# A change to a kernel

A Trainium2 kernel in raw Bass. Each change is traced through the code before it is run; then its result is given, and at the end why.

## The inputs

From the reference program:

~~~python
D_MODEL = 1024
BATCH = 1
SEQ = 512
DEPTH = 1
HEAD_DIM = 64
DIFF_HEADS = 4
DIFF_V_DIM = 2 * HEAD_DIM
DSA_HEADS = 4
DSA_LATENT = 128
DSA_V_DIM = 64
IDX_HEADS = 8
IDX_DIM = 32
DSA_TOPK_MAX = 256
MOBA_HEADS = 4
MOBA_BLOCK = 256
MOBA_TOPK_MAX = 3
N_BUCKETS = 32
MAX_DISTANCE = 128
N_BIAS_HEADS = DIFF_HEADS + DSA_HEADS + MOBA_HEADS
D_FF = 4 * D_MODEL
Q_BLOCK = 128
MOBA_Q_CHUNK = 32
EPS = 1e-6
A_Q = DIFF_HEADS * 2 * HEAD_DIM
A_K = DIFF_HEADS * 2 * HEAD_DIM
A_V = DIFF_HEADS * DIFF_V_DIM
B_Q = DSA_HEADS * DSA_LATENT
B_KV = DSA_LATENT
B_IQ = IDX_HEADS * IDX_DIM
B_IK = IDX_DIM
B_IW = IDX_HEADS
C_QKV = MOBA_HEADS * HEAD_DIM
G_COLS = 3 * D_MODEL
SPLIT_SIZES = (A_Q, A_K, A_V, B_Q, B_KV, B_IQ, B_IK, B_IW, C_QKV, C_QKV, C_QKV, G_COLS)
IN_COLS = A_Q + A_K + A_V + B_Q + B_KV + B_IQ + B_IK + B_IW + 3 * C_QKV + G_COLS
DEPTH_2 = 2
DEEPNORM_ALPHA = (2 * DEPTH_2) ** 0.25
DEEPNORM_BETA = (8 * DEPTH_2) ** -0.25
LN_EPS = 1e-5
CONV_CH = D_MODEL
def setup_inputs(seed=0):
    out = dict(first_inputs(seed))
    for name, value in second_inputs(seed + 1).items():
        if name != "x":
            out[name + "_2"] = value
    return out
def setup_inputs(seed=0):
    import zlib
    import numpy as np
    out = dict(_drawn_inputs(seed))
    spreads = {}
    factors = {'norm_mix': 4.771,
     'gate_b': 8.0,
     'diff_subln': 7.499,
     'dsa_kv_norm': 8.0,
     'norm_mlp': 3.163,
     'even_conv_b_2': 8.0,
     'even_conv_ln_g_2': 8.0,
     'even_conv_ln_b_2': 8.0,
     'even_ssm_conv_b_2': 8.0,
     'even_d_skip_2': 8.0,
     'even_ssm_norm_g_2': 8.0,
     'odd_head_norm_g_2': 8.0}
    for name, (base, spread) in spreads.items():
        noise = np.random.default_rng([zlib.crc32(name.encode()), seed]).standard_normal(out[name].shape)
        drawn = base * np.exp(spread * noise) if base else spread * noise
        out[name] = __import__('jax').numpy.asarray(drawn.astype(out[name].dtype))
    for name, factor in factors.items():
        out[name] = (out[name] * factor).astype(out[name].dtype)
    return out
~~~

## The kernel

This version passes the check below. Parts that the changes do not touch are left out, as marked.

~~~python
import math
from contextlib import ExitStack
import numpy as np
import concourse.bass as bass
from concourse import mybir
F32 = mybir.dt.float32
F32R = mybir.dt.float32r
ALU = mybir.AluOpType
ACT = mybir.ActivationFunctionType
AX = mybir.AxisListType
P = 128
D = 1024
S = 512
KC = D // P
NT = S // P
NEG = -1.0e30
TAKEN = -3.0e38
HEADS = 4
DH = 64
IDX_HEADS = 8
IDX_DIM = 32
BUCKETS = 32
TOPK = min(256, S // 4)
FF = 4 * D
FC = FF // P
LAM_INIT = 0.8 - 0.6 * math.exp(0.0)
COL_AQ, COL_AK, COL_AV, COL_BQ = 0, 512, 1024, 1536
COL_BKV = 2048
COL_IQ = COL_BKV + 128
COL_IK = COL_IQ + 256
COL_IW = COL_IK + 32
COL_CQ = COL_IW + 8
COL_CK = COL_CQ + 256
COL_CV = COL_CK + 256
COL_G = COL_CV + 256
ALPHA = 4 ** 0.25
CONV_W = 31
SSM_CONV = 4
SSM_HEADS = 16
XBC = D + 2 * 2 * 128
XBC_C = XBC // P
EV_VAL, EV_GATE, EV_Z, EV_XBC, EV_DT = 0, D, 2 * D, 3 * D, 3 * D + XBC
GLA_HEADS = 4
GLA_C = 64
OD_Q, OD_K, OD_V, OD_G, OD_LOW = 0, 512, 1024, 2048, 3072
GLA_RANK = 16
MEM = 256
WC = 128
RAW_SLOTS = 5
HIGH_SLOTS = 3
SPLIT_AHEAD = HIGH_SLOTS - 1
ARENA = 25728
HALF = S // 2
# ... lines 54 to 60 stand in the diff
XBC_ORDER = (0, 1, 2, 3, 8, 10, 4, 5, 6, 7, 9, 11)
XBC_FIRST = 10
def t5_bucket(n):
    n = np.maximum(n, 0)
    nf = np.maximum(n, 1).astype(np.float32)
    half = BUCKETS // 2
    large = half + (np.log(nf / np.float32(half)) / np.float32(math.log(128 / half)) * np.float32(half)).astype(np.int32)
    return np.where(n < half, n, np.minimum(large, BUCKETS - 1))
def shape_constants():
    i = np.arange(P)
    ident = np.eye(P, dtype=np.float32)
    upper = (i[:, None] <= i[None, :]).astype(np.float32)
    seg_mask = np.where(i[:, None] <= i[None, :], 0.0, NEG).astype(np.float32)
    again = np.tile((np.arange(S) % GLA_C != 0).astype(np.float32), (P, 1))
    causal = np.zeros((P, S), np.float32)
    causal[:, S - P:] = np.where(i[:, None] >= i[None, :], 0.0, NEG)
    square = np.concatenate([ident, upper, seg_mask, again, causal, ident[::-1]], axis=1)
    width = 640
    dist = (S - 1) - np.arange(width)
    onehot = np.zeros((BUCKETS + 1, width), np.float32)
    bucket = t5_bucket(dist)
    for m in range(width):
        onehot[bucket[m], m] = 1.0
    onehot[BUCKETS] = np.where(dist < 0, NEG, 0.0)
    return np.ascontiguousarray(square), onehot
class Progress:
    def __init__(self, sem, name, known):
        self.sem, self.name, self.known = sem, name, known
        self.count, self.marks = 0, {}
    def up(self, *mark, by=1):
        self.count += by
        if mark:
            self.marks[mark] = self.count
        return by
    def at(self, *mark):
        return 1 if self.known is None else self.known[mark]
class Once:
    def __init__(self, e):
        self.e, self.seen = e, {}
    def wait_ge(self, progress, *mark):
        value = mark[0] if isinstance(mark[0], int) else progress.at(*mark)
        if value > self.seen.get(progress.name, 0):
            self.seen[progress.name] = value
            self.e.wait_ge(progress.sem, value)
class Ring:
    def __init__(self, name, bufs, rings, after=None):
        self.bufs, self.after, self.known = bufs, after, rings.known and rings.known[name]
        self.place, self.freed, self.n = {}, {}, 0
        self.holds, self.out, self.before = [None] * len(bufs), set(), {}
        self.progress = rings.progress
        rings.made[name] = self
    def until(self, i):
        if self.holds[i] is None:
            return self.after.ended(i) if self.after else (self.progress["pe"], 0)
        if self.known is None:
            return self.progress["pe"], 1
        name, count = self.known["freed"][self.holds[i]]
        return self.progress[name], count
    def ended(self, i):
        if self.known is None:
            return self.progress["pe"], 1
        key = self.known["holds"][i]
        if key is None:
            return self.after.ended(i) if self.after else (self.progress["pe"], 0)
        name, count = self.known["freed"][key]
        return self.progress[name], count
    def hold(self, i, *key):
        progress, count = self.until(i)
        self.before[key] = progress.name, count
        self.holds[i], self.place[key] = key, i
        self.out.add(i)
    def held(self, *key):
        if self.known is None:
            return self.progress["pe"], 1
        name, count = self.known["before"][key]
        return self.progress[name], count
    def back(self, i):
# ... lines 138 to 146 left out
    def of(self, *key):
        return self.bufs[0 if self.known is None else self.known["place"][key]]
    def free(self, progress, *key):
        self.freed[key] = progress.name, progress.count
# ... lines 151 to 155 left out
class Unit:
    def __init__(self, name, m, dram, x="X", tokens=S, split=True, first=True, final=True, pair=False, out=None,
# ... lines 158 to 161 left out
        self.kc, self.cols = dram[0].shape[0] // P, sum(d.shape[1] for d in dram)
# ... lines 163 to 169 left out
def in_parts(name, parts, groups):
    return [Unit(name, m, [w[:, m * P:(m + 1) * P]], x, first=p == 0, final=p == len(parts) - 1, out=(name, m),
                 apart=group == groups[-1])
            for group in groups for p, (w, x) in enumerate(parts) for m in group]
def plan(A):
# ... lines 175 to 177 left out
    plans = {"mod": [Unit("mod", 2 * k + h, [A["ada_w"][0][k * P:(k + 1) * P, h * D:(h + 1) * D]], split=False)
# ... lines 179 to 198 left out
    for i in range(6):
        plans["index", i] = [next(fill), next(rest)]
# ... lines 201 to 220 left out
    def mlp(stage, w1, w2, x):
        plans[stage, "ff1"] = after_norm((stage, "ff1"), columns_of(("ff1", stage), w1, 0, FF, x))
        parts = [(w2[i * D:(i + 1) * D, :], ("f", stage, i)) for i in range(4)]
        before_norm((stage, "ff2"), in_parts(("ff2", stage), parts, (range(4), range(4, KC - TAIL), range(KC - TAIL, KC))))
# ... lines 225 to 293 left out
    for name, us in plans.items():
        if name[-1] == "lead":
            first = every.index(us[0])
# ... lines 297 to 299 left out
    for j, u in enumerate(plans["mod"][:len(ADA_PLACES)]):
# ... lines 301 to 315 left out
    plans["project parts"] = [project[:2]] + [[u] for u in project[2:]]
    return plans, every, by_name
def program(nc, A, out, schedule):
    ctx = ExitStack()
    with ctx:
# ... lines 321 to 386 left out
        lin = Ring("lin", banks[0:4], rings)
# ... lines 388 to 392 left out
        before = None
# ... lines 394 to 411 left out
        for n, names in enumerate(pack_lists):
            at = 0
            for name, rows in names:
                col[name] = (n, at, rows)
                at += rows
# ... lines 417 to 474 left out
        ws_index = Ring("ws index", ws_bufs, rings, after=ws_diff)
        ws_rows = Ring("ws rows", ws_bufs, rings, after=ws_index)
        of_ada = lambda u: "pe" if u.m >= ADA_LATE else "dve"
        mods = plans["mod"]
# ... lines 479 to 560 left out
        DEEPNORM = {("out", 1): (1, 0), ("xo", 0): (1, 1), ("ff2", 1): (1, 2),
                    ("out", 2): (2, 0), ("xo", 1): (2, 1), ("ff2", 2): (2, 2)}
        stage_of = lambda u: RESIDUAL.get(u.name) or DEEPNORM[u.name]
        BLOCK_NORMS = tuple(DEEPNORM.values())
        def half_place(u, half):
            if u.apart:
                return lin if half == 0 or u.m == KC - 1 else att4, (*u.out, half), slice(0, HALF)
            return lin, u.out, HALVES[half]
        BEFORE = {(1, 1): (1, 0), (1, 2): (1, 1), (2, 0): (1, 2), (2, 1): (2, 0), (2, 2): (2, 1)}
        NORMED = {(1, 0): "X5", (1, 1): "X6", (1, 2): "X7", (2, 0): "X9", (2, 1): "X10"}
        acc_s, acc_q = stat[:, 0, :], stat[:, 1, :]
        squares_of = lambda st: conv_q if st == "conv" else acc_q
        conv_bank = [banks[3], banks[7]]
        mean, msq, rstd = (stat[:, j, :] for j in range(3))
        def unit_mark(name, m):
            return "unit", unit_of[name, m].n
        def splits_of():
            to, done = {}, -1
            for u in units:
                ahead = sum(v.split for v in units[u.n + 1:done + 1])
                while done < min(u.n + RAW_SLOTS - 1, len(units) - 1) and (done < u.n or ahead < SPLIT_AHEAD):
                    done += 1
                    ahead += done > u.n and units[done].split
                to[u.n] = done
            for name, us in plans.items():
                if name[-1] == "lead":
                    for u, v in zip(units[us[0].n - TAIL:us[0].n], us):
                        to[u.n] = v.n
                    to[us[0].n] = us[-1].n + 1
                    to[us[1].n], to[us[2].n] = us[-1].n + 2, us[-1].n + 2
            return to
        split_to = splits_of()
        taps = [(0, t) for t in range(1, CONV_W)]
        for m in range(1, KC):
            ahead = 6 if m % 2 else 28
            at = (m - 1) * (CONV_W - 1) + ahead
            taps[at:] = [v for t in range(1, CONV_W) for v in ([(m - 1, t + ahead)] if t + ahead < CONV_W else []) + [(m, t)]]
        tap_slots = {("gv", "lead"): 6} | {("gv", i): 8 for i in range(14)} | {("xbc", m): 3 for m in XBC_ORDER[:8]}
        tap_slots |= {("scan", st): 3 for st in STEPS}
        out_items = plans["y lead"] + plans["y out"]
        tap_slots |= {("y out", i): 0 if isinstance(u, Step) else 3 if u.name != "yout" else 2 if i < 3 else 5
                      for i, u in enumerate(out_items)}
        tap_slots["conv wait",] = (CONV_W - 1) * KC - sum(tap_slots.values())
        slot_taps, conv_ends, taps_done = {}, {}, 0
        for slot, n in tap_slots.items():
            slot_taps[slot] = taps[taps_done:taps_done + n]
            conv_ends[slot] = [m for m, t in slot_taps[slot] if t == CONV_W - 1]
            taps_done += n
        assert sorted(v for ts in slot_taps.values() for v in ts) == [(m, t) for m in range(KC) for t in range(1, CONV_W)]
        def chunk_of(u, k):
            if isinstance(u.x, str):
                if u.x[0] == "X":
                    return XH[:, k, :], XL[:, k, :]
                if u.x == "ya":
                    return bias_r[:, k, :], aq_r[:, k, :]
                if u.x == "yc":
                    return bias_r[:, 8 + k, :], cq_r[:, k, :]
                if u.x == "yb":
                    return bias_r[:, 4 + k, :], ob_r[:, k, :]
                return y_high[:, k, :], y_low[:, k, :]
            if u.x[0] == "f":
                m = u.x[2] * KC + k
                return ffn_high(m), ffn_low[:, m, :]
            return (mem_high[:, k, :], mem_low[:, k, :]) if u.x[0] == "mem" else (out_high[:, k, :], out_low[:, k, :])
        def sync_program(e):
            w = Once(e)
            e.dma_start(xin, A["x"][0].rearrange("(t p) n -> p t n", p=P)).then_inc(d_x.sem, d_x.up("x", by=16))
            w.wait_ge(pool, "packs zero")
            for name, _ in pack_lists[0]:
                n, at, rows = col[name]
                e.dma_start(packs[at:at + rows, n, :], pack_rows(name)).then_inc(d_pack[n].sem, d_pack[n].up("all", by=16))
            e.dma_start(lamb[0:BUCKETS, 0:12], A["rel_bias"]).then_inc(d_table.sem, d_table.up("table", by=16))
            e.dma_start(onehot, A["c_onehot"]).then_inc(d_onehot.sem, d_onehot.up("onehot", by=16))
            for u in units:
                if u.raw == RAW_SLOTS:
                    w.wait_ge(pe, "unit", u.room.n)
# ... lines 637 to 643 stand in the diff
                        w.wait_ge(pe, "unit", old.n)
                c = 0
                for d in u.dram:
                    dst = chunks(raw_slots[u.raw][0], u.kc, u.cols)[:, :, c:c + d.shape[1]]
                    e.dma_start(dst, d.rearrange("(k p) n -> p k n", p=P)).then_inc(
                        d_raw[u.raw].sem, d_raw[u.raw].up("unit", u.n, by=16))
                    c += d.shape[1]
            for t in range(NT):
                for half in range(2):
                    w.wait_ge(act if half else dve, "out", t, half)
                    e.dma_start(out[0, t * P:(t + 1) * P, half * 512:(half + 1) * 512],
                                ot[:, t, half * 512:(half + 1) * 512]).then_inc(d_out.sem, d_out.up("all", by=16))
            w.wait_ge(d_out, "all")
            w.wait_ge(d_strip, "strip")
        def tensor_program(e):
            w = Once(e)
            turning = []
            def flush():
                while turning:
                    u = turning.pop(0)
                    g = gate_ring.of("turn", u.name, u.m)
                    b, freed = att_now[0].take("turn", u.name, u.m)
                    w.wait_ge(*freed)
                    w.wait_ge(act, "turned", u.name, u.m)
                    for j in range(u.tokens // P):
                        if u.name == "iw":
                            last = e.matmul(b[:, j * 8:(j + 1) * 8], g[0:8, j * P:(j + 1) * P], ident[0:8, 0:8],
                                            start=True, stop=True)
                        elif u.name == "dt":
                            last = e.transpose(b[:, j * 16:(j + 1) * 16], g[0:16, j * P:(j + 1) * P], ident[0:16, 0:16])
                        else:
                            last = e.transpose(b[:, j * P:(j + 1) * P], g[:, j * P:(j + 1) * P], ident)
                    last.then_inc(pe.sem, pe.up("turn", u.name, u.m))
                    gate_ring.free(pe, "turn", u.name, u.m)
            def bank_of(u):
                if not u.first:
                    return lin.of(*u.out)
                b, freed = lin.take(*u.out)
                w.wait_ge(*freed)
                return b
            def half_bank(u, half):
                ring, key, cols = half_place(u, half)
                if not u.first or half and not u.apart:
                    return ring.of(*key)[:, cols]
                b, freed = ring.take(*key)
                w.wait_ge(*freed)
                return b[:, cols]
            def tail_products(u, half):
                b, hs = half_bank(u, half), HALVES[half]
                hi, lo = chunks(high_flat(u), u.kc, u.cols), chunks(flat(u, 1), u.kc, u.cols)
                if half and not u.apart:
                    w.wait_ge(dve, "h", stage_of(u), u.m, 0)
                for k in range(u.kc):
                    xh, xl = chunk_of(u, k)
                    w.wait_ge(act, "high", u.n)
                    w.wait_ge(act, "xh", u.x, k)
                    e.matmul(b, hi[:, k, :], xh[:, hs], start=u.first and k == 0, stop=False)
                    w.wait_ge(dve, "xl", u.x, k)
                    e.matmul(b, hi[:, k, :], xl[:, hs], start=False, stop=False)
                    w.wait_ge(low_by[u.low], "low", u.n)
                    last = e.matmul(b, lo[:, k, :], xh[:, hs], start=False, stop=u.final and k == u.kc - 1)
                last.then_inc(pe.sem, pe.up(*(("unit", u.n) if half else ("half", u.n))))
            def lead_products(us, half, sums=None, sums_at=4):
                hs = HALVES[half]
                outs = [(lin.of(*u.out) if half else bank_of(u))[:, hs] for u in us]
                for k in range(KC):
                    for u, b in zip(us, outs):
                        hi, lo = chunks(high_flat(u), u.kc, u.cols), chunks(flat(u, 1), u.kc, u.cols)
                        xh, _ = chunk_of(u, k)
                        w.wait_ge(act, "high", u.n)
                        w.wait_ge(act, "xh", u.x, k, half)
                        e.matmul(b, hi[:, k, :], xh[:, hs], start=k == 0, stop=False)
                        w.wait_ge(low_by[u.low], "low", u.n)
                        e.matmul(b, lo[:, k, :], xh[:, hs], start=False, stop=False)
                    if sums and k == sums_at:
                        sums()
# ... lines 720 to 765 left out
            def ada_total(m):
                b, freed = att_now[0].take("ada", m)
                w.wait_ge(*freed)
                w.wait_ge(dve, "ada sum", m)
# ... lines 770 to 781 left out
            def mod_rows(b, i):
                k = MOD_ROWS[i]
                for h in range(2):
                    u = mods[2 * k + h]
                    w.wait_ge(d_raw[u.raw], "unit", u.n)
                    w.wait_ge(dve, "cond")
                    for j in range(KC):
                        at = i * 16 + h * KC + j
                        last = e.matmul(b[:, at:at + 1], flat(u, 0)[:, j * P:(j + 1) * P], cond[:, k, :], start=True, stop=True)
                last.then_inc(pe.sem, pe.up("mod rows", i))
            late_bank = [None]
            def ada_late():
                late_bank[0], freed = att_now[0].take("late")
                w.wait_ge(*freed)
                run("b fill")
            def memory_turn(li, k):
                b, freed = att_now[0].take("mem", li, k)
                w.wait_ge(*freed)
                w.wait_ge(d_mem[li], "mem")
                for kk in range(2):
                    for t in range(2):
                        last = e.transpose(b[:, kk * MEM + t * P:kk * MEM + (t + 1) * P],
                                           mem[:, t, (k + kk) * P:(k + kk + 1) * P], ident)
                last.then_inc(pe.sem, pe.up("mem", li, k))
            def run(stage):
                run_units(plans[stage])
            def run_units(steps):
                steps = list(steps)
                while steps:
                    u = steps.pop(0)
                    if isinstance(u, Step):
                        memory_turn(u.name[1], u.m)
                    elif u.name == "ada" and of_ada(u) == "pe":
                        ada_column(u, late_bank[0][:, u.m:u.m + 1])
                    elif u.name == "ada":
                        if u.m > 16:
                            ada_total(u.m - 1)
                    elif u.apart:
                        for half in range(2):
                            tail_products(u, half)
                    else:
                        group = [u, steps.pop(0)] if u.pair else [u]
                        products(group)
                        for v in group:
                            if v.name in TURNED:
                                flush()
                                turning.append(v)
            def column_sums(st, ring, acc, progress, *mark):
                b, freed = ring.take(*st)
                w.wait_ge(*freed)
                w.wait_ge(progress, *mark)
                e.matmul(b[:, :], ones[:, :], acc, start=True, stop=True).then_inc(pe.sem, pe.up(*st))
            def rms_sums(st, chunks_):
                if chunks_ == 1:
                    column_sums(("q", st), att_now[0], acc_q, act, "sq", st, 0)
                else:
                    column_sums(("q", st), att_now[0], acc_q, dve, "sumq", st, chunks_ - 1)
            def layer_sums(st):
                column_sums(("m", st), att_now[0], acc_s, pool, "sums", st, KC - 1)
                column_sums(("q", st), att_now[0], acc_q, dve, "sumq", st, KC - 1)
            att_now = [att]
            w.wait_ge(d_const, "const")
            w.wait_ge(dve, "ones")
            def turn_pack(n):
                b, freed = att.take("pack", n)
                w.wait_ge(*freed)
                w.wait_ge(pool, "packs zero")
                w.wait_ge(d_pack[n], "all")
                e.transpose(b[:, 0:P], packs[:, n, :], ident).then_inc(pe.sem, pe.up("pack", n))
            turn_pack(0)
            w.wait_ge(d_x, "x")
            for k in range(KC):
                b, freed = att.take("hx", k)
                w.wait_ge(*freed)
                for t in range(NT):
                    last = e.transpose(b[:, t * P:(t + 1) * P], xin[:, t, k * P:(k + 1) * P], ident)
                last.then_inc(pe.sem, pe.up("hx", k))
            for n in range(1, 5):
                turn_pack(n)
# ... lines 861 to 866 stand in the diff
                w.wait_ge(*freed)
                w.wait_ge(d_table, "table")
                w.wait_ge(d_onehot, "onehot")
                w.wait_ge(dve, "table row")
                e.matmul(b[0:12, 0:c1 - c0], table, onehot[:, c0:c1], start=True, stop=True).then_inc(
                    pe.sem, pe.up("strip", c0))
            def flip_over(h):
                b, freed = att.take("flip", h)
# ... lines 875 to 889 stand in the diff
                    flip_over(h)
            flush()
            def scores(key, q, k, qt, *marks):
                b, freed = att_now[0].take("s", *key)
                w.wait_ge(*freed)
                for progress, *mark in marks:
                    w.wait_ge(progress, *mark)
                e.matmul(b[:, 0:(qt + 1) * P], q, k, start=True, stop=True).then_inc(pe.sem, pe.up("s", *key))
            def turn_rows(key, row_ring, row_key, qt, progress):
                row = row_ring.of(*row_key)
                b, freed = att_now[0].take("t", *key)
                w.wait_ge(*freed)
                w.wait_ge(progress, "attn", *key)
                for kt in range(qt + 1):
                    last = e.transpose(b[:, kt * P:(kt + 1) * P], row[:, kt * P:(kt + 1) * P], ident)
                last.then_inc(pe.sem, pe.up("t", *key))
                row_ring.free(pe, *row_key)
            def weigh(key, b, v, first, final):
                w.wait_ge(act, "pt", *key, NT - 1)
                for kt in range(NT):
                    last = e.matmul(b[:, kt * P:S], v(kt), PT[:, kt, kt * P:S], start=first and kt == 0,
                                    stop=final and kt == NT - 1)
                last.then_inc(pe.sem, pe.up("o", *key))
            def diff_out(h):
                b, freed = att.take("o", "a", h)
                w.wait_ge(*freed)
                w.wait_ge(act, "stored", "av", h)
                weigh(("a", h), b, lambda kt: av[:, kt, h * P:(h + 1) * P], True, True)
            for i in range(17):
                if i < 16:
                    h, qt = tiles[i]
                    for m in range(2):
                        rows = slice(DH * m, DH * (m + 1))
                        scores(("a", h, qt, m), aq[rows, h, qt * P:(qt + 1) * P], ak[rows, h, 0:(qt + 1) * P], qt,
                               (act, "aq", h), (act, "ak", h))
                run(("diff", i))
                if i % 4 == 1 and i >= 5:
                    diff_out((i - 5) // 4)
                if i:
                    h, qt = tiles[i - 1]
                    turn_rows(("a", h, qt), ws_diff, ("a", h, qt, 0), qt, dve)
                if i % 4 == 2 and i >= 6:
                    rms_sums(("a", (i - 6) // 4), 1)
                if i == 12:
                    rms_sums("kv", 1)
                if i == 14:
                    b, freed = att.take("kv turn")
                    w.wait_ge(*freed)
                    w.wait_ge(dve, "kvT")
                    for t in range(NT):
                        last = e.transpose(b[:, t * P:(t + 1) * P], kvT[:, t * P:(t + 1) * P], ident)
                    last.then_inc(pe.sem, pe.up("kv turn"))
            flush()
            n = 0
            for qt in range(1, NT):
                for h in range(IDX_HEADS):
                    r = IDX_DIM * (h % 4)
                    scores(("i", h, qt), iq[r:r + IDX_DIM, h // 4, qt * P:(qt + 1) * P], ik[r:r + IDX_DIM, 0:(qt + 1) * P], qt,
                           (act, "iq", 1), (act, "ik", 0))
                    if h % 4 == 3:
                        run(("index", n))
                        if n == 0:
                            diff_out(HEADS - 1)
                        if n == 1:
                            rms_sums(("a", HEADS - 1), 1)
                        n += 1
            att_now[0] = att3
            w.wait_ge(*att.ended(3))
            def block_out(h):
                if h % 2 == 0:
                    _, freed = att_out.take("o", "c", h // 2)
                    w.wait_ge(*freed)
                w.wait_ge(act, "stored", "cv", 1)
                weigh(("c", h), att_out.of("o", "c", h // 2), lambda kt: cv[:, kt, h, :], h % 2 == 0, h % 2 == 1)
            for i in range(17):
                if i < 16:
                    h, qt = tiles[i]
                    rows = slice(DH * (h % 2), DH * (h % 2 + 1))
                    scores(("c", h, qt), cq[rows, h // 2, qt * P:(qt + 1) * P], ck[rows, h // 2, 0:(qt + 1) * P], qt,
# ... lines 969 to 1296 left out
        def scalar_program(e):
# ... lines 1298 to 1412 left out
            def evacuate(u):
# ... lines 1414 to 1457 left out
                elif name == "xbc":
# ... lines 1459 to 1465 left out
                    if m:
                        xbc_half(XBC_ORDER[XBC_ORDER.index(m) - 1])
# ... lines 1468 to 1514 left out
            for n in (1, 2):
                for name, _ in pack_lists[n]:
                    _, at, rows = col[name]
                    e.dma_start(packs[at:at + rows, n, :], pack_rows(name)).then_inc(d_pack[n].sem, d_pack[n].up("all", by=16))
# ... lines 1519 to 1548 left out
            for i, part in enumerate(plans["project parts"]):
# ... lines 1550 to 1590 left out
            for qt in range(1, NT):
                for h in range(IDX_HEADS):
# ... lines 1593 to 1598 left out
                    if h % 4 == 3:
# ... lines 1600 to 1603 left out
                        run(("index", n))
# ... lines 1605 to 1999 left out
        def vector_program(e):
# ... lines 2001 to 2024 left out
            def residual(u, half=None):
# ... lines 2026 to 2031 left out
                if st == "r0":
                    w.wait_ge(dve, "mod", 23)
                    e.scalar_tensor_tensor(out=h, in0=b, scalar=gate(0, m), in1=h, op0=ALU.mult, op1=ALU.add).then_inc(
                        dve.sem, dve.up(*mark))
                elif st == "r1":
                    w.wait_ge(dve, "late mod")
# ... lines 2038 to 2131 left out
            def evacuate(u):
# ... lines 2133 to 2169 left out
                elif name == "xbc":
# ... lines 2171 to 2183 left out
                    if m:
                        xbc_end(XBC_ORDER[XBC_ORDER.index(m) - 1])
# ... lines 2186 to 2197 left out
            def ada_sum(u):
                a, freed = ada_ring.take(u.m)
                wt = chunks(flat(u, 0), KC, P)
                w.wait_ge(*freed)
                w.wait_ge(d_raw[u.raw], "unit", u.n)
                w.wait_ge(dve, "cond")
                for k in range(2):
                    e.tensor_scalar(a[:, k, :], wt[:, k, :], cond[:, k, :], None, ALU.mult).then_inc(dve.sem, dve.up())
                for k in range(2, KC):
                    w.wait_ge(dve, dve.count - 1)
                    e.scalar_tensor_tensor(out=a[:, k % 2, :], in0=wt[:, k, :], scalar=cond[:, k, :], in1=a[:, k % 2, :],
                                           op0=ALU.mult, op1=ALU.add).then_inc(dve.sem, dve.up("ada sum", u.m))
            def ada_total(m):
                b = att_now[0].of("ada", m)
                w.wait_ge(pe, "ada", m)
                e.tensor_tensor(modc[:, m:m + 1], b[:, 0:1], column("ada_b", m), ALU.add).then_inc(dve.sem, dve.up("mod", m))
                att_now[0].free(dve, "ada", m)
            def ada_late():
                m, n = ADA_LATE, 48 - ADA_LATE
                w.wait_ge(pe, *unit_mark("ada", 47))
                e.tensor_tensor(modc[:, m:m + n], att_now[0].of("late")[:, m:m + n], columns("ada_b", m, n), ALU.add).then_inc(
                    dve.sem, dve.up("late mod"))
                att_now[0].free(dve, "late")
            def memory_part(li, k):
                b = att_now[0].of("mem", li, k)
                w.wait_ge(act, "xh", ("mem", li), k)
                e.tensor_tensor(mem_low[:, k:k + 2, :], b[:, :].rearrange("p (a b) -> p a b", a=2),
                                mem_high[:, k:k + 2, :].bitcast(F32), ALU.subtract).then_inc(
                    dve.sem, dve.up("xl", ("mem", li), k))
                dve.marks["xl", ("mem", li), k + 1] = dve.count
                att_now[0].free(dve, "mem", li, k)
            def run_steps(steps):
                steps = list(steps)
                while steps:
                    u = steps.pop(0)
                    if isinstance(u, Step):
                        memory_part(u.name[1], u.m)
                        continue
                    lower_ahead(u.n)
                    if u.name == "ada" and of_ada(u) == "pe":
                        continue
                    if u.name == "ada":
                        if u.m > 16:
                            ada_total(u.m - 1)
                        ada_sum(u)
                    else:
                        evacuate(u)
                        if u.pair:
                            evacuate(steps.pop(0))
            def run(stage):
                run_steps(plans[stage])
            e.memset(ones[:, :], 1.0).then_inc(dve.sem, dve.up())
            e.memset(eps_t[:, 0:1], 1e-6).then_inc(dve.sem, dve.up())
            e.memset(eps_t[:, 1:2], 1e-5).then_inc(dve.sem, dve.up("ones"))
            def turn_pack(n):
                w.wait_ge(pe, "pack", n)
                e.tensor_copy(vec[:, n, :], att.of("pack", n)[:, 0:P]).then_inc(dve.sem, dve.up("vec", n))
                att.free(dve, "pack", n)
            turn_pack(0)
            ct = cond[:, :, 0]
            w.wait_ge(act, "cond tanh")
            e.scalar_tensor_tensor(out=ct, in0=ct, scalar=1.0, in1=columns("c", 0, KC), op0=ALU.add, op1=ALU.mult).then_inc(
                dve.sem, dve.up())
            w.wait_ge(dve, dve.count)
            e.tensor_scalar(ct, ct, 0.5, None, ALU.mult).then_inc(dve.sem, dve.up("cond"))
            e.memset(lamb[BUCKETS:BUCKETS + 1, 0:12], 1.0).then_inc(dve.sem, dve.up("table row"))
            def mod_sum(k):
                for h in range(2):
                    u = mods[2 * k + h]
                    w.wait_ge(d_raw[u.raw], "unit", u.n)
                    w.wait_ge(dve, "cond")
                    if k == 0:
                        e.tensor_scalar(mod_sums[h], flat(u, 0), cond[:, k, :], None, ALU.mult).then_inc(
                            dve.sem, dve.up("mod sum", u.m))
                    else:
                        w.wait_ge(dve, summed[h])
                        e.scalar_tensor_tensor(out=mod_sums[h], in0=flat(u, 0), scalar=cond[:, k, :], in1=mod_sums[h],
# ... lines 2275 to 2289 stand in the diff
            e.tensor_tensor(mod, b[:, 0:16], columns("ada_b", 0, 16), ALU.add).then_inc(dve.sem, dve.up("mod bias"))
            w.wait_ge(dve, "mod bias")
            e.tensor_tensor(mod, b[:, 16:32], mod, ALU.add).then_inc(dve.sem, dve.up("mod part"))
# ... lines 2293 to 2301 stand in the diff
                w.wait_ge(dve, "mod", 39 if i else 15)
                e.scalar_tensor_tensor(out=s, in0=s, scalar=1.0, in1=columns(name, 0, 8), op0=ALU.add, op1=ALU.mult).then_inc(
                    dve.sem, dve.up("gain", i))
            gains(0, "norm_mix")
            def scaled(k):
                o, freed = sq_rings["n0"].take(k)
                w.wait_ge(*freed)
                w.wait_ge(act, "rstd", "mix")
                w.wait_ge(dve, "gain", 0)
                e.scalar_tensor_tensor(out=o, in0=hT[:, k, :], scalar=gain(0, k), in1=stat[:, 0, :],
                                       op0=ALU.mult, op1=ALU.mult).then_inc(dve.sem, dve.up("scaled", 0, k))
            scaled(0)
            for k in range(KC):
                if k < KC - 1:
                    scaled(k + 1)
                w.wait_ge(act, "xh", "X0", k)
                e.scalar_tensor_tensor(out=XL[:, k, :], in0=sq_rings["n0"].of(k), scalar=shift(0, k), in1=XH[:, k, :].bitcast(F32),
                                       op0=ALU.add, op1=ALU.subtract).then_inc(dve.sem, dve.up("xl", "X0", k))
                sq_rings["n0"].free(dve, k)
            w.wait_ge(d_lam, "lam")
            for j in range(2):
                w.wait_ge(dve, dve.count)
                e.tensor_tensor(pr, dl[:, j * 128:j * 128 + 64], dl[:, j * 128 + 64:j * 128 + 128], ALU.mult).then_inc(
                    dve.sem, dve.up())
                w.wait_ge(dve, dve.count)
                e.tensor_reduce(lam[:, j:j + 1], pr, AX.X, ALU.add).then_inc(dve.sem, dve.up("lam sums"))
            w.wait_ge(act, "lam exp")
            e.tensor_tensor(lam[:, 2:3], lam[:, 1:2], lam[:, 0:1], ALU.subtract).then_inc(dve.sem, dve.up())
            w.wait_ge(dve, dve.count)
            e.tensor_scalar(lam[:, 2:3], lam[:, 2:3], -LAM_INIT, None, ALU.add).then_inc(dve.sem, dve.up("lam"))
            e.tensor_scalar(sub_g, column("diff_subln"), 1.0 - LAM_INIT, None, ALU.mult).then_inc(dve.sem, dve.up("sub g"))
            e.tensor_scalar(gbh[:, :], columns("gate_b", 0, 24), 0.5, None, ALU.mult).then_inc(dve.sem, dve.up("gbh"))
            run("project")
            w.wait_ge(act, "flip", 11)
            def rows_begin(ring, key, qt, scale, hb, extra=None):
                n = (qt + 1) * P
                b = att_now[0].of("s", *key)
                row, freed = ring.take(*key)
                st, st_freed = st_ring.take(*key)
                row = row[:, 0:n]
                w.wait_ge(*freed)
                w.wait_ge(*st_freed)
                w.wait_ge(pe, "s", *key)
                e.scalar_tensor_tensor(out=row, in0=b[:, 0:n], scalar=scale, in1=bias[:, hb, S - n:S],
                                       op0=ALU.mult, op1=ALU.add).then_inc(dve.sem, dve.up())
                att_now[0].free(dve, "s", *key)
                if extra is not None:
                    w.wait_ge(dve, dve.count)
                    e.tensor_tensor(row, row, extra, ALU.add).then_inc(dve.sem, dve.up())
                w.wait_ge(dve, dve.count)
                e.tensor_reduce(st[:, 0:1], row, AX.X, ALU.max, negate=True).then_inc(dve.sem, dve.up("max", *key))
            def rows_sum(key):
                st = st_ring.of(*key)
                w.wait_ge(act, "exp", *key)
                e.reciprocal(st[:, 2:3], st[:, 1:2]).then_inc(dve.sem, dve.up("recip", *key))
            def diff_end(h, qt):
                n = (qt + 1) * P
                keys = [("a", h, qt, m) for m in range(2)]
                for key in keys:
                    rows_sum(key)
                r0, r1 = (ws_diff.of(*key)[:, 0:n] for key in keys)
                s0, s1 = (st_ring.of(*key) for key in keys)
                w.wait_ge(dve, dve.count)
                e.tensor_tensor(s1[:, 3:4], s1[:, 2:3], lam[:, 2:3], ALU.mult).then_inc(dve.sem, dve.up())
                e.tensor_scalar(r0, r0, s0[:, 2:3], None, ALU.mult).then_inc(dve.sem, dve.up())
                w.wait_ge(dve, dve.count)
                e.scalar_tensor_tensor(out=r0, in0=r1, scalar=s1[:, 3:4], in1=r0, op0=ALU.mult, op1=ALU.add).then_inc(
                    dve.sem, dve.up("attn", "a", h, qt))
                ws_diff.free(dve, "a", h, qt, 1)
                for m in range(2):
                    st_ring.free(dve, "a", h, qt, m)
            def diff_out(h):
                w.wait_ge(pe, "o", "a", h)
                e.tensor_copy(aq[:, h, :], att.of("o", "a", h)[:, :]).then_inc(dve.sem, dve.up("oa", h))
                att.free(dve, "o", "a", h)
            def diff_norm(h):
                w.wait_ge(act, "rstd", ("a", h))
# ... lines 2379 to 2401 left out
            def top_round(*qts):
                accs = [pick[:, qt - 1, 0:(qt + 1) * P] for qt in qts]
                w.wait_ge(dve, "index", max(qts))
# ... lines 2405 to 2417 left out
            for qt in range(1, NT):
                acc = pick[:, qt - 1, 0:(qt + 1) * P]
                for h in range(IDX_HEADS):
# ... lines 2421 to 2432 left out
                    if h == IDX_HEADS - 1:
                        w.wait_ge(dve, dve.count)
                        w.wait_ge(d_const, "const")
                        e.tensor_tensor(acc, acc, causal[:, S - (qt + 1) * P:S], ALU.add).then_inc(dve.sem, dve.up("index", qt))
                    if h % 4 == 3:
                        if n == 3:
                            diff_low(HEADS - 1)
                        run(("index", n))
# ... lines 2441 to 2993 left out
        def gpsimd_program(e):
# ... lines 2995 to 3080 left out
            for n in range(6):
                run(("index", n))
# ... lines 3083 to 3250 left out
~~~

## The check

Each version is built for the chip and then run in the instruction-level simulator with its race detector on. The run must end, and the outputs must be finite and agree with the reference within bounds. A version can fail by a data race, a semaphore race, a deadlock, NaN or inf, wrong values, a read of memory that it has not written, or a refusal by the build. The simulator fills memory that was never written with NaN and refuses most reads of bytes that still belong to an earlier tile.

## Change 1, to the kernel above

~~~diff
--- before.py
+++ after.py
@@ -54,7 +54,7 @@
 HALVES = (slice(0, HALF), slice(HALF, S))
 TAIL = LEAD = 3
 O_LEAD = 8192
-MOD_ROWS = (2, 3)
+MOD_ROWS = (3, 5, 7)
 ADA_PLACES = tuple(4864 + 1024 * j for j in range(7)) + tuple(14848 + 1024 * j for j in range(6))
 ADA_LATE = 40
 STEPS = range(16)
@@ -637,7 +637,10 @@
                 if u.raw_before:
                     old = u.raw_before
                     if old.name == "mod":
-                        w.wait_ge(dve, "mod sum", old.m)
+                        if old.m // 2 in MOD_ROWS:
+                            w.wait_ge(pe, "mod rows", MOD_ROWS.index(old.m // 2))
+                        else:
+                            w.wait_ge(dve, "mod sum", old.m)
                     elif old.name == "ada" and of_ada(old) == "dve":
                         w.wait_ge(dve, "ada sum", old.m)
                     else:
@@ -861,6 +864,7 @@
             rows_bank, freed = lin.take("mod rows")
             w.wait_ge(*freed)
             mod_rows(rows_bank, 0)
+            mod_rows(rows_bank, 1)
             rms_sums("mix", KC)
             for c0, c1 in STRIP_PARTS:
                 b, freed = att.take("strip", c0)
@@ -875,15 +879,15 @@
                 w.wait_ge(*freed)
                 w.wait_ge(d_flip[h % NT], "flip", h)
                 e.matmul(b[:, :], flip, flips[h % NT], start=True, stop=True).then_inc(pe.sem, pe.up("flip", h))
-            mod_rows(rows_bank, 1)
             b, freed = lin.take("mod")
             w.wait_ge(*freed)
             for h in range(2):
-                w.wait_ge(dve, "mod sum", 2 * (KC - 1) + h)
+                w.wait_ge(dve, "mod sum", 2 * (KC - 2) + h)
                 for j in range(KC):
                     last = e.matmul(b[:, h * KC + j:h * KC + j + 1], mod_sums[h][:, j * P:(j + 1) * P], ones[:, 0:1],
                                     start=True, stop=True)
             last.then_inc(pe.sem, pe.up("mod"))
+            mod_rows(b, 2)
             for i, part in enumerate(plans["project parts"]):
                 run_units(part)
                 for h in (i + 1,) if i else (0, 1):
@@ -2275,15 +2279,14 @@
                                                op0=ALU.mult, op1=ALU.add).then_inc(dve.sem, dve.up("mod sum", u.m))
                     summed[h] = dve.count
             summed = [0, 0]
-            mod_sum(0)
+            for k in range(3):
+                mod_sum(k)
             for n in range(1, 5):
                 turn_pack(n)
-            mod_sum(1)
+            mod_sum(4)
             for k in range(KC):
                 add_square("mix", k)
-            for k in range(2, KC):
-                if k not in MOD_ROWS:
-                    mod_sum(k)
+            mod_sum(6)
             b, mod = lin.of("mod rows"), modc[:, 0:16]
             w.wait_ge(pe, "mod rows", 1)
             w.wait_ge(dve, "vec", 0)
@@ -2293,9 +2296,12 @@
             lin.free(dve, "mod rows")
             for u in mods:
                 lower_ahead(u.n)
+            b = lin.of("mod")
             w.wait_ge(dve, "mod part")
-            w.wait_ge(pe, "mod")
-            e.tensor_tensor(mod, lin.of("mod")[:, 0:16], mod, ALU.add).then_inc(dve.sem, dve.up("mod", 15))
+            w.wait_ge(pe, "mod rows", 2)
+            e.tensor_tensor(mod, b[:, 0:16], mod, ALU.add).then_inc(dve.sem, dve.up("mod parts"))
+            w.wait_ge(dve, "mod parts")
+            e.tensor_tensor(mod, b[:, 32:48], mod, ALU.add).then_inc(dve.sem, dve.up("mod", 15))
             lin.free(dve, "mod")
             def gains(i, name):
                 s = modc[:, 24 * i + 8:24 * i + 16]
~~~

### Trace

1. Hunks in order.
 - `MOD_ROWS` goes from `(2, 3)` to `(3, 5, 7)`.
 - Sync: the wait before refilling a slot last held by a "mod" unit becomes `pe "mod rows"` for row blocks in `MOD_ROWS`.
 - PE: `mod_rows(rows_bank, 1)` moves ahead of `rms_sums("mix", KC)` and the strip products.
 - PE: the awaited "mod sum" becomes `2 * (KC - 2) + h`, and `mod_rows(b, 2)` is added into the "mod" bank of ring `lin`.
 - DVE: sums become k = 0, 1, 2, then packs 1 to 4, then 4, then the squares, then 6.
 - DVE: the final add waits for `pe "mod rows" 2`, adds columns 0:16, marks "mod parts", then adds 32:48 and marks ("mod", 15).

2. Is every row block counted once? KC = 8. DVE accumulates k = 0, 1, 2, 4, 6. `mod_rows` i = 0, 1, 2 takes k = 3, 5, 7. Each `mod_rows` uses units `2 * k + h`: 6 and 7, then 10 and 11, then 14 and 15, against `cond[:, k, :]`. Together that is 0 to 7 with none repeated. k = 0 stays the first sum, so the initialising `tensor_scalar` still runs first.

3. Columns: `at = i * 16 + h * KC + j`. For i = 0 this gives 0 to 15, for i = 1 it gives 16 to 31, both in `rows_bank`. For i = 2 the range is 32 to 47, in `b`. The summed products write `b` columns 0 to 15. DVE reads rows 0:16 and 16:32 from "mod rows", then 0:16 and 32:48 from "mod". Every column read has been written, and 48 fp32 columns fit a 512-column bank.

4. Could the start flags in the "mod" bank spoil earlier columns? Each matmul has `start=True, stop=True` on its own column, and none accumulates on a later one. The Trainium skill's page on PSUM says the first-matmul flag clears bits over the bank, not data. Columns 0 to 15 therefore keep their values while 32 to 47 are written.

5. Does DVE meet PE in one bank? For "mod rows", DVE waits for `pe "mod rows" 1`, which is on the last matmul into that bank. For "mod", the old wait `pe "mod"` would now be too early, because PE goes on writing the same bank. The new wait is `w.wait_ge(pe, "mod rows", 2)`, on the last of the 16 added matmuls. The TensorE page states that matmuls complete in program order, so this count covers the products with mark "mod" as well. `lin.free(dve, "mod")` comes after the second read, and its recorded count includes ("mod", 15). Both banks close.

6. DVE ordering within `modc[:, 0:16]`. "mod bias" is awaited before "mod part", "mod part" before "mod parts", and `w.wait_ge(dve, "mod parts")` stands before the last add. `gains` waits for ("mod", 15), still carried by the final instruction. Each add has one PSUM input and one SBUF input, which is legal on this engine.

7. Does PE see the finished sums? DVE's last `mod_sum` is k = 6, marks ("mod sum", 12) and ("mod sum", 13). PE waits for `2 * (KC - 2) + h` = 12 and 13. Between sums of the same half, `w.wait_ge(dve, summed[h])` holds the chain: k = 1 after 0, k = 2 after 1, k = 4 after 2, k = 6 after 4. No later DVE line in view rewrites `mod_sums` before PE reads them.

8. Missing marks: ("mod sum", m) no longer exists for m = 6, 7, 10, 11, 14, 15. The printed users are the sync wait and the PE wait. The sync branch tests `old.m // 2 in MOD_ROWS`: 14 // 2 = 7 gives index 2, 10 // 2 = 5 gives index 1, 12 // 2 = 6 takes the DVE mark. All these marks are made. Any user in the omitted lines cannot be judged.

9. Slot reuse and deadlock. `plans["mod"][:len(ADA_PLACES)]` covers 7 + 6 = 13 units, which suggests 0 to 12 have their own places and 13 to 15 sit in ordinary raw slots; the assigning lines are left out. Take the harsher case anyway, five rotating slots. Unit 5 waits for sum 0, 6 for sum 1, 7 for sum 2, 8 and 9 for sums 3 and 4, 10 for sum 5. All of these are the leading DVE sums, which need only units 0 to 5. Unit 11 waits for `mod rows` 0, 12 likewise, 13 and 14 for sums 8 and 9, 15 for `mod rows` 1. Each is produced by work needing only earlier units.

10. PE and DVE against each other. PE order: packs 1 to 4, rows 0, rows 1, mix sums, strips, mod products, rows 2. DVE's packs come after sums 0 to 2, which wait only for DMA and `cond`. PE's rows 0 and 1 need units 6, 7, 10, 11 and `cond`. The mix sums need DVE's squares, which come after sum 4 (units 8, 9). The mod products need sum 6 (units 12, 13), which DVE does without waiting for the mix result. DVE then waits for rows 1, already earlier on PE than the sums. No cycle.

11. `lower_ahead(u.n)` over all mods runs on DVE before the wait for rows 2. Could it require a unit whose load waits for rows 2? `splits_of` stops when `ahead` reaches `SPLIT_AHEAD` = 2, so from unit 15 it reaches about units 16 and 17 if both are split. With five rotating slots these replace 11 and 12, freed by rows 1 and sum 12. If 13 to 15 hold three slots, two others are free for 16 and 17. The refills of 14 and 15 serve units beyond. Even where a refill does wait for rows 2, PE reaches rows 2 after sum 6, which DVE issued before `lower_ahead`, so nothing waits back.

12. Bytes of units 10 and 11, now read by PE instead of DVE. Can something overwrite them first? A refill through sync is ordered by the new branch. Anything ordered after ("mod", 15) is ordered after `pe "mod rows" 1` and 2, since DVE waits for both before that mark. Units 4 and 5 go the other way, to DVE, and precede the same mark. An overwriter in the omitted lines that relied on a narrower order is not visible.

13. Operands of the added matmuls: the stationary operand is `flat(u, 0)` in 128-column slices and the moving operand one column of `cond`, the same forms as rows 0, after `d_raw` and "cond" waits. Rows 2 needs units 14 and 15 loaded, awaited through `w.wait_ge(d_raw[u.raw], "unit", u.n)`. The bytes are written before the read.

14. Weighing: sums, columns, waits and slot releases all agree. The riskiest new access is DVE's read of `b[:, 0:16]` and `b[:, 32:48]` in the bank PE extends, closed by `w.wait_ge(pe, "mod rows", 2)`. The remaining risk is an omitted line tied to arena reuse or a lost mark. The forecast is a pass.

Verdict before the run: it passes the check (chance of passing: 87 in 100).

### Result

The version passed the check. It also gave the right result on a Trainium2 chip.

## Why change 1 passed

A near version failed with a data race:

~~~text
PsumBankConflict: PSUM bank conflict (core 0): PE WRITE(ps0) and the earlier DVE READ(ps0) both use PSUM bank 0, partitions 0-31, and nothing orders them: the earlier instruction is DVE instruction #30 and engine PE is only synchronized with DVE instructions through #28.
Prior Instruction I-4564 : DVE TensorTensor wait:S[s_dve]>=29 out=[dt.float32@modc_set:[[56, 128], [1, 16]]] in=[dt.float32@ps0_set+16:[[512, 128], [1, 16]], dt.float32@modc_set:[[56, 128], [1, 16]]] op=AluOpType.add  update:S[s_dve]++1
[cut]
~~~

From that version to this one:

~~~diff
--- before.py
+++ after.py
@@ -888,5 +888,5 @@
                                     start=True, stop=True)
             last.then_inc(pe.sem, pe.up("mod"))
-            mod_rows(rows_bank, 2)
+            mod_rows(b, 2)
             for i, part in enumerate(plans["project parts"]):
                 run_units(part)
@@ -2294,14 +2294,14 @@
             w.wait_ge(dve, "mod bias")
             e.tensor_tensor(mod, b[:, 16:32], mod, ALU.add).then_inc(dve.sem, dve.up("mod part"))
+            lin.free(dve, "mod rows")
             for u in mods:
                 lower_ahead(u.n)
+            b = lin.of("mod")
             w.wait_ge(dve, "mod part")
-            w.wait_ge(pe, "mod")
-            e.tensor_tensor(mod, lin.of("mod")[:, 0:16], mod, ALU.add).then_inc(dve.sem, dve.up("mod parts"))
+            w.wait_ge(pe, "mod rows", 2)
+            e.tensor_tensor(mod, b[:, 0:16], mod, ALU.add).then_inc(dve.sem, dve.up("mod parts"))
+            w.wait_ge(dve, "mod parts")
+            e.tensor_tensor(mod, b[:, 32:48], mod, ALU.add).then_inc(dve.sem, dve.up("mod", 15))
             lin.free(dve, "mod")
-            w.wait_ge(dve, "mod parts")
-            w.wait_ge(pe, "mod rows", 2)
-            e.tensor_tensor(mod, b[:, 32:48], mod, ALU.add).then_inc(dve.sem, dve.up("mod", 15))
-            lin.free(dve, "mod rows")
             def gains(i, name):
                 s = modc[:, 24 * i + 8:24 * i + 16]
~~~

The easiest place to break is the third row block. PE now adds `mod_rows(b, 2)` after the "mod" products, into a `lin` bank that DVE also reads. The version holds because these products go into `b`, the "mod" bank, and DVE touches that bank only after `w.wait_ge(pe, "mod rows", 2)`, PE's last write there. TensorE matmuls complete in program order (skill page), so this wait covers the "mod" products too. "mod rows" is read after `pe "mod rows" 1` and freed after its last read.

The near version wrote `mod_rows(rows_bank, 2)` into the bank that DVE was reading as `b[:, 0:16]` and `b[:, 16:32]`, after waiting only for rows 1. The message shows this: a PE write to `ps0` against DVE instruction #30, a `TensorTensor` add whose input is `ps0_set+16`, 16 columns, which is the `b[:, 16:32]` add; PE was synchronized only through #28. Disjoint columns do not help: the PSUM page forbids two engines in one bank and quadrant at once. It also read the "mod" bank after `pe "mod"` alone; with its third block elsewhere, that was enough there.

The trace in hindsight. The forecast was right, and step 5 decided it: it names the wait that became too early and the line that replaces it. Recounts hold: blocks 0, 1, 2, 4, 6 and 3, 5, 7; columns 0 to 15, 16 to 31, 32 to 47; sum marks 12 and 13. Step 8 is inexact: only the marks for m = 10, 11, 14 and 15 are lost, since the old `MOD_ROWS = (2, 3)` already kept `mod_sum` from making those for 4 to 7, and the change adds 4 and 5. Step 9 assumed slot places whose assigning lines are left out, and step 11 leaned on that for the refills; steps 8 and 12 left unseen users of marks and bytes open. The simulator pass settles these for the checker: no missing mark, deadlock or early overwrite. On the chip the result was right in the run reported, which does not by itself prove every order.

To carry over. When matmuls are moved or added into a PSUM bank that another engine reads, check that the reader's wait covers the last write to that whole bank, or that the writes after the read wait for it, since disjoint columns in one bank and quadrant still conflict.
